# A change to a kernel

A Trainium2 kernel in raw Bass. Each change is traced through the code before it is run; then its result is given, and at the end why.

## The inputs

From the reference program:

~~~python
D_MODEL = 1024
BATCH = 1
SEQ = 128
DEPTH = 2
DEC_BATCH = 1
DEC_SEQ = 128
PAST_LEN = 128
GRID_W = 64
MIX_WIDTH = D_MODEL
HEAD_DIM = 64
ATT_WIDTH = MIX_WIDTH // 2
N_ATT_HEADS = ATT_WIDTH // HEAD_DIM
N_KV_HEADS = N_ATT_HEADS // 4
ML_WIDTH = MIX_WIDTH - ATT_WIDTH
N_ML_HEADS = 4
ML_HEAD_DIM = ML_WIDTH // N_ML_HEADS
MLSTM_CHUNK = 64
Q_BLOCK = 128
ROPE_BASE = 10000.0
N_EXPERTS = 16
N_EXPERT_GROUPS = 4
EXPERTS_PER_GROUP = N_EXPERTS // N_EXPERT_GROUPS
TOP_K = 2
D_EXPERT = 512
EPS = 1e-6
IN_WIDTHS = (ATT_WIDTH, N_KV_HEADS * HEAD_DIM, N_KV_HEADS * HEAD_DIM,
             ML_WIDTH, ML_WIDTH, ML_WIDTH, ML_WIDTH, 2 * N_ML_HEADS, 2 * N_ML_HEADS)
D_IN = sum(IN_WIDTHS)
kernel_name = 'hybrid_mlstm_gqa_grouped_moe_diffusion_step'
_drawn_inputs = setup_inputs
def setup_inputs(seed: int = 0) -> dict:
    key = jax.random.key(seed)
    ks = jax.random.split(key, 26)
    nrm = lambda k, shape, s=1.0: jax.random.normal(k, shape, jnp.float32) * s
    L = DEPTH
    return {
        'x_prompt': nrm(ks[0], (BATCH, SEQ, D_MODEL)),
        'x_sample': nrm(ks[1], (DEC_BATCH, DEC_SEQ, D_MODEL)),
        'c': nrm(ks[2], (DEC_BATCH, D_MODEL)),
        'cache_k': nrm(ks[3], (DEC_BATCH, L, PAST_LEN, N_KV_HEADS, HEAD_DIM)),
        'cache_v': nrm(ks[4], (DEC_BATCH, L, PAST_LEN, N_KV_HEADS, HEAD_DIM)),
        'state_C': nrm(ks[5], (DEC_BATCH, L, 2, N_ML_HEADS, ML_HEAD_DIM, ML_HEAD_DIM), 0.3),
        'state_n': nrm(ks[6], (DEC_BATCH, L, 2, N_ML_HEADS, ML_HEAD_DIM), 0.3),
        'state_m': nrm(ks[7], (DEC_BATCH, L, 2, N_ML_HEADS), 0.5),
        'c_ctx': nrm(ks[8], (D_MODEL,)),
        'w_mod': nrm(ks[9], (L, D_MODEL, 6 * D_MODEL), 0.5 * D_MODEL ** -0.5),
        'b_mod': nrm(ks[10], (L, 6 * D_MODEL), 0.02),
        'g_mix': 1.0 + nrm(ks[11], (L, D_MODEL), 0.1),
        'g_ffn': 1.0 + nrm(ks[12], (L, D_MODEL), 0.1),
        'w_in': nrm(ks[13], (L, D_MODEL, D_IN), D_MODEL ** -0.5),
        'b_igate': nrm(ks[14], (L, 2, N_ML_HEADS), 0.1),
        'b_fgate': jnp.linspace(3.0, 6.0, N_ML_HEADS, dtype=jnp.float32) + nrm(ks[15], (L, 2, N_ML_HEADS), 0.1),
        'g_q': 1.0 + nrm(ks[16], (L, HEAD_DIM), 0.1),
        'g_k': 1.0 + nrm(ks[17], (L, HEAD_DIM), 0.1),
        'g_mh': 1.0 + nrm(ks[18], (L, ML_WIDTH), 0.1),
        'w_out': nrm(ks[19], (L, MIX_WIDTH, D_MODEL), MIX_WIDTH ** -0.5),
        'w_router': nrm(ks[20], (D_MODEL, N_EXPERTS), D_MODEL ** -0.5),
        'b_router': nrm(ks[21], (N_EXPERTS,), 0.01),
        'w_e_gate': nrm(ks[22], (L, N_EXPERTS, D_MODEL, D_EXPERT), D_MODEL ** -0.5),
        'w_e_up': nrm(ks[23], (L, N_EXPERTS, D_MODEL, D_EXPERT), D_MODEL ** -0.5),
        'w_e_down': nrm(ks[24], (L, N_EXPERTS, D_EXPERT, D_MODEL), D_EXPERT ** -0.5),
    }
def setup_inputs(seed=0):
    import zlib
    import numpy as np
    out = dict(_drawn_inputs(seed))
    spreads = {}
    factors = {'g_q': 5.595, 'state_m': 2.681}
    for name, (base, spread) in spreads.items():
        noise = np.random.default_rng([zlib.crc32(name.encode()), seed]).standard_normal(out[name].shape)
        drawn = base * np.exp(spread * noise) if base else spread * noise
        out[name] = __import__('jax').numpy.asarray(drawn.astype(out[name].dtype))
    for name, factor in factors.items():
        out[name] = (out[name] * factor).astype(out[name].dtype)
    return out
~~~

## The kernel

This version passes the check below. Parts that the changes do not touch are left out, as marked.

~~~python
from collections import deque
from contextlib import ExitStack
import numpy as np
import concourse.bass as bass
from concourse import mybir
F32 = mybir.dt.float32
I32 = mybir.dt.int32
BF16 = mybir.dt.bfloat16
ALU = mybir.AluOpType
ACT = mybir.ActivationFunctionType
AX_X = mybir.AxisListType.X
P = 128
D = 1024
KD = D // P
DEPTH = 2
NB = 2
# ... lines 17 to 21 left out
MH = 4
MD = 128
ML = MH * MD
E = 16
# ... lines 26 to 32 left out
PAIRS = E // 2
QUADS = E // 4
# ... lines 35 to 40 left out
RING = 7
# ... lines 42 to 54 left out
def shape_constants():
    t = np.arange(P)
    out = np.zeros((P, C_END), np.float32)
# ... lines 58 to 66 left out
    out[:, C_IOTA:C_IOTA + P] = t[None, :] + 1
    out[:, C_TIE:C_TIE + 16] = np.where(np.arange(4)[None, :] < np.arange(4)[:, None], np.float32(0.0),
                                        np.finfo(np.float32).tiny).reshape(1, 16)
    for q in range(4):
        for e in range(NG):
            i, d, h = e // 8, e // 4 % 2, e % 4
            out[32 * q + e, C_SELG + 64 * i + 32 * d + h] = 1.0
            out[32 * q + e, C_SELR + e] = 1.0
    return out
SECTION_CHUNKS = {(l, s): (16 * s, 16) for l in range(DEPTH) for s in range(3)}
SECTION_CHUNKS[1, 2], SECTION_CHUNKS[1, 3] = (32, 8), (40, 8)
SECTION_CHUNKS[0, -1], SECTION_CHUNKS[0, 0] = (0, 8), (4, 8)
HALVED = ("mk", "mq", "mv")
def section_slots(l, s):
    return SECTION_CHUNKS[l, s][1] // 4
def section_reads(l, s, i):
    return sum(section_slots(*sec) - 1 for sec in SECTION_CHUNKS if sec < (l, s) and sec[1] != 1) + i
def last_section(l):
# ... lines 85 to 92 stand in the diff
    plan = {}
    def put(key, bank, signalled=True):
        plan[key] = (bank, uses[bank], fulls[bank])
        uses[bank] += 1
        fulls[bank] += signalled
    for l in range(DEPTH):
        put(("rows", l), 6)
    for r in range(4):
        put(("x", r), r)
    for s in (-1, 0):
        put(("modrow", 0, s), 7)
        put(("modcol", 0, s), 7)
    for l in range(DEPTH):
        rot = [0]
        def turn(key):
            put((key, l), rot[0] % 4)
            rot[0] += 1
        put((("ssq1part", 0), l), 5 if l == 0 else 1)
# ... lines 111 to 114 left out
        for g in PROJ:
            for b in range(NB):
                if l == 0 and g == "mv":
                    put((("mv", b), 0), 4 + b)
                else:
                    turn((g, b))
# ... lines 121 to 127 left out
        for b in range(NB):
            turn(("mkT", b))
        put(("modcol", l, 1), rot[0] % 4)
        rot[0] += 1
        for b in range(NB):
            turn(("ST", b))
# ... lines 134 to 139 left out
            att(k)
        for b in range(NB):
            for h in range(MH):
                if b == 1:
                    turn(("inter", h))
                turn(("num", b, h))
        for h in range(MH):
            turn(("C", h))
        turn("nT")
        for b in range(NB):
            turn(("mlT", b))
        for sec in later_sections(l)[1:]:
            put(("modrow", *sec), 7)
            put(("modcol", *sec), 7)
        for i in range(4):
            turn(("mix", i))
        put(("shiftdot", l), 5)
# ... lines 157 to 165 stand in the diff
        for i in range(4):
            put((("scat", i), l), 4 + i)
        for pair in range(PAIRS):
            put((("gate", pair), l), 1)
            put((("up", pair), l), 2)
            if pair % 2 == 1 and pair < PAIRS - 1:
                for i in range(4):
                    put((("gather", pair // 2 + 1, i), l), i % 2)
            put((("turn", pair), l), 3)
            put((("down", pair, 0), l), 3)
            put((("down", pair, 1), l), 2)
        for i in range(4):
            put((("y", i), l), 4 + i)
    for r in range(4):
        put(("out", r), r)
    return plan
PROJ = {"mk": (1280, 512), "mq": (768, 512), "mv": (1792, 512), "aq": (0, 512), "akv": (512, 256),
        "mo": (2304, 512)}
def weight_plan():
    order = deque(range(RING))
    last, uses = {}, {}
    plan = {}
    def put(key):
        slot = order.popleft()
        plan[key] = (slot, uses.get(slot, 0), last.get(slot))
# ... lines 191 to 207 stand in the diff
                put(("mod", *sec, i))
        for i in range(2):
            put(("out", l, i))
        for i in range(section_slots(*last_section(l))):
            put(("mod", *last_section(l), i))
        order = list(order)
        order = deque([*order[:l], *BESIDE, OVER, *order[l:]])
        for p in range(PAIRS):
            for i in range(6):
                put(("expert", l, p, i))
        order = deque(slot for slot in order if slot < RING)
    return plan
def build(nc, t):
    banks, weights = bank_plan(), weight_plan()
    with ExitStack() as ctx:
        def sem(name):
            return ctx.enter_context(nc.semaphore(name))
        def sb(name, shape, dt=F32, where=ctx):
            return where.enter_context(nc.sbuf_tensor(name, shape, dt))
        ps = [ctx.enter_context(nc.psum_tensor(f"ps{i}", [P, 512], F32)) for i in range(8)]
        ring = sb("ring", [P, RING, KD * WB])
# ... lines 229 to 233 left out
        cols = sb("cols", [P, DEPTH, ROWS_L])
        modc = sb("modc", [P, 2, MODC, NB])
        amp = sb("amp", [P, 2, 2, KD, NB])
        wg = sb("wg", [P, DEPTH * KD * NG + 16])
        wr = sb("wr", [P, KD, E])
        gbc = sb("gbc", [64, DEPTH, 2])
        gqk = sb("gqk", [P, DEPTH, 2, HD])
        brt = sb("brt", [P, E])
        m0 = sb("m0", [64, DEPTH, NB])
# ... lines 243 to 254 left out
        mnew = sb("mnew", [64, DEPTH])
        sdot = sb("sdot", [NB, E])
        zeros = sb("zeros", [P, 1], BF16)
        count_i = sb("count_i", [P, DEPTH], I32)
# ... lines 259 to 261 left out
        with ExitStack() as mixer:
# ... lines 263 to 265 left out
            mk = sb("mk", [P, NB, ML], where=mixer)
            kw = sb("kw", [P, 2, MH, MD], where=mixer)
            mv = sb("mv", [P, NB, MH, MD + 1], where=mixer)
# ... lines 269 to 287 left out
        on = qkr[:, :, 0:NQ * HD]
# ... lines 289 to 298 left out
        sq2 = xe
        h2 = lists
        htok = hT.ap().rearrange("p k t -> p (k t)").rearrange("p (b k c) -> p b k c", b=NB, k=KD)
        pick = lists[:, 0:4, :].rearrange("p k t -> p (k t)").rearrange("p (b e c) -> p b e c", b=NB, e=E)
# ... lines 303 to 306 left out
        awr = early[:, 0:(KD * NB + 1) * E]
# ... lines 308 to 313 left out
        xtok = ring[:, RING - 1, 0:NB * D].rearrange("p (b d) -> p b d", b=NB)
        otok = sq2[:, :, :].rearrange("p k t -> p (k t)").rearrange("p (b d) -> p b d", b=NB)
        rowsin = prob[0:ROWS_L, 0:DEPTH * P].rearrange("p (l c) -> p l c", l=DEPTH)
# ... lines 317 to 321 left out
        mod_read = sem("mod_read")
# ... lines 323 to 335 left out
        (spill_turn, spill_landed, spill_pick, spill_gathered, spill_in, spill_hidden, spill_exp, spill_silu,
         spill_act, spill_turned, spill_cols, spill_down, spill_back) = (
            [sem(f"{n}{l}") for l in range(DEPTH)] for n in (
# ... lines 339 to 343 left out
        sum_step = sem("sum_step")
# ... lines 345 to 348 left out
        def taken(eng, *keys):
            for key in keys:
                bank, n, _ = banks[key]
                eng.wait_ge(bank_read[bank], n + 1)
        def free(key):
            return bank_read[banks[key][0]]
        def mod_row(l, s):
            n = section_slots(l, s)
            return ring[:, weights["mod", l, s, n - 1][0], 0:n * P]
# ... lines 358 to 372 left out
        def slot_space(slot):
            if slot < RING:
                return ring[:, slot, :]
            return over[:, :] if slot == OVER else beside[:, slot - RING, :]
        def turned(p):
            return p % 2 if p < PAIRS - 2 else 0
        def out_rows(p):
            if p < PAIRS - 2:
# ... lines 381 to 384 left out
        def squares_before(l, which):
            return 8 * l + 4 * which - (l > 0 and which == 1)
        def heads_of(i):
            return range(4 * (i // 2) + i % 2, 4 * (i // 2) + 4, 2) if i < 4 else range(i - 4, NQ, 2)
        def per_col(ap, width):
            return ap.unsqueeze(len(ap.shape)).broadcast_to([*ap.shape, width])
        def repeat(ap, n):
            return ap.unsqueeze(1).broadcast_to([ap.shape[0], n, *ap.shape[1:]])
        block = ctx.enter_context(nc.Block())
        @block.sync
        def _(sp):
# ... lines 396 to 401 left out
            def expert_read(l, p, i):
                if i in (0, 2):
                    sp.wait_ge(first_read, 2 * PAIRS * l + 2 * p + i // 2 + 1)
                else:
                    full(sp, (("gate", p) if i == 1 else ("up", p) if i == 3 else ("down", p, 1), l))
            def was_read(key):
                if key[0] == "mod":
                    _, ml, ms, i = key
                    if ms == 1 and i < section_slots(ml, ms) - 1:
                        sp.wait_ge(sum_step, SUM_STEPS * ml + 2 * NB * (i + 1))
                    elif i < section_slots(ml, ms) - 1:
                        sp.wait_ge(mod_read, section_reads(ml, ms, i + 1))
                    else:
                        full(sp, ("modcol", ml, ms))
                elif key[0] == "out":
                    full(sp, (("mix", 2 * key[2] + 1), key[1]))
                elif key[0] == "expert":
                    expert_read(*key[1:])
                else:
                    full(sp, ((key[0], 1), key[1]))
            def load_section(l, s, *which):
                first, chunks = SECTION_CHUNKS[l, s]
                n = section_slots(l, s)
                k = KD // n
                for i in which or range(n):
                    load(("mod", l, s, i), w_mod[l, :, k * i:k * (i + 1), first * P:(first + chunks) * P], k=k)
            def load(key, src, width=WB, k=KD):
                slot, _, last = weights[key]
                if last is not None:
                    was_read(last)
                elif slot == RING - 1:
                    taken(sp, ("x", 0), ("x", 1), ("x", 2), ("x", 3))
                dst = ring[:, slot, 0:KD * width].rearrange("p (k n) -> p k n", k=k)
                sp.dma_start(dst, src).then_inc(slot_landed[slot], 16)
            sp.dma_start(condr[:, 0, :], t["c_ctx"].rearrange("(p k) -> p k", k=KD)).then_inc(cond_in, 16)
            sp.dma_start(condr[:, 1, :], t["c"][0].rearrange("(p k) -> p k", k=KD)).then_inc(cond_in, 16)
            sp.dma_start(cst[:, 0:P], t["constants"][:, 0:P]).then_inc(const_in, 16)
            for b, name in enumerate(("x_prompt", "x_sample")):
                sp.dma_start(xtok[:, b, :], t[name][0]).then_inc(x_in, 16)
# ... lines 441 to 448 stand in the diff
                c0, width = PROJ[g]
                sp.dma_start(ring[:, weights[g, 0][0], :].rearrange("p (k n) -> p k n", k=KD)[:, ks, :],
# ... lines 451 to 456 stand in the diff
                load_rows(g, slice(KD // 2, KD), slot_landed[weights[g, 0][0]])
            for l in range(DEPTH):
# ... lines 459 to 466 stand in the diff
                    load(("out", l, i), w_out[l, :, :, i * WB:(i + 1) * WB])
                load_section(*last_section(l))
                blocks = (w_gate, w_gate, w_up, w_up, w_down, w_down)
                for p in range(PAIRS):
                    parts = 2 if p == PAIRS - 1 else 1
                    for i, w in enumerate(blocks):
                        slot, _, last = weights["expert", l, p, i]
                        if last is not None:
                            was_read(last)
                        if last is None or last[1] < l:
                            if slot in BESIDE:
                                full(sp, ("o01", l))
                            elif slot == OVER:
                                full(sp, (("mlT", 1), l))
                                sp.wait_ge(state_out, 16 * STATE_OUTS * (l + 1))
                        if i < 4:
                            lo = KD // 2 * (i % 2)
                            sp.dma_start(slot_space(slot).rearrange("p (j k n) -> p j k n", j=2, k=KD // 2),
                                         w[l, 2 * p:2 * p + 2, :, lo:lo + KD // 2, :].rearrange("j p k n -> p j k n"))\
                                .then_inc(slot_landed[slot], 16)
                        else:
                            n = KF // parts
                            sp.dma_start(slot_space(slot).rearrange("p (k n) -> p k n", k=KF)[:, 0:n, :],
                                         w[l, 2 * p + i - 4, :, 0:n, :]).then_inc(slot_landed[slot], 16)
                for j in range(2):
                    slot = weights["expert", l, PAIRS - 1, 4 + j][0]
                    sp.dma_start(slot_space(slot).rearrange("p (k n) -> p k n", k=KF)[:, KF // 2:KF, :],
                                 w_down[l, 2 * PAIRS - 2 + j, :, KF // 2:KF, :]).then_inc(last_half, 16)
                with sp.If(largest(sp, l) > SLOTS):
                    for p in range(PAIRS - 2, PAIRS):
                        for i in range(6):
                            if weights["expert", l, p, i][0] in SPILL_SLOTS:
                                expert_read(l, p, i)
                    with sp.Fori(0, E) as e:
                        sp.wait_ge(spill_turn[l], SPILLS * e + 1)
                        for k, w in enumerate((w_gate, w_up, w_down)):
                            sp.dma_start(spill_weights(k).rearrange("p (k n) -> p k n", k=(KD, KD, KF)[k]),
                                         w[l, e]).then_inc(spill_landed[l], 16)
                    sp.wait_ge(spill_turn[l], SPILLS * E + 1)
            for half in range(2):
                for b, name in enumerate(("y_prompt", "y_sample")):
                    taken(sp, ("out", 2 * half + b))
                    c = slice(half * 512, half * 512 + 512)
                    sp.dma_start(t[name][0][:, c], otok[:, b, c]).then_inc(y_out, 16)
            sp.wait_ge(y_out, 16 * 2 * NB)
        @block.tensor
        def _(pe):
# ... lines 514 to 520 left out
            def landed(key):
                slot, n, _ = weights[key]
                pe.wait_ge(slot_landed[slot], 16 * (n + 1))
                return slot_space(slot)
            def section_rows(l, s, *which):
                n = section_slots(l, s)
                width, rows_in_slot = n * P, KD // n
                if 0 in which:
                    begin(("modrow", l, s))
                bank = ps[banks["modrow", l, s][0]]
                for i in which:
                    w = landed(("mod", l, s, i)).rearrange("p (k n) -> p k n", k=rows_in_slot)
                    for k in range(rows_in_slot):
                        c = NB * (rows_in_slot * i + k)
                        for g in range(4):
                            mm = pe.matmul(bank[32 * g:32 * g + 32, 0:width], cT[:, c:c + 32], w[:, k, g * width:(g + 1) * width],
                                           start=(c == 0), stop=(c == NB * (KD - 1)))
                    if i < n - 1:
                        mm.then_inc(mod_read, 1)
                    else:
                        done(("modrow", l, s), mm)
            def feature_rows(s, *which):
                bank = begin(("modrow", 0, s)) if 0 in which else ps[banks["modrow", 0, s][0]]
                for v in which:
                    w = landed(("mod", 0, s, v)).rearrange("p (k n) -> p k n", k=KD)
# ... lines 546 to 553 left out
            def section_columns(l, s):
                taken(pe, ("modrow", l, s))
                bank = begin(("modcol", l, s))
                for j in range(section_slots(l, s)):
                    mm = pe.transpose(bank[:, j * P:(j + 1) * P], mod_row(l, s)[:, j * P:(j + 1) * P], ident)
                done(("modcol", l, s), mm)
            def norm_sums(key, square, n, ks, first, last):
                if first:
                    begin(key)
                bank = ps[banks[key][0]]
                pe.wait_ge(square_a, n + ks[-1] // 2 + 1)
                for k in ks:
                    mm = pe.matmul(bank[:, 0:TOK], ones[:, :], square[:, k, :], start=first and k == ks[0],
                                   stop=last and k == ks[-1])
                if last:
                    done(key, mm)
            def norm_parts(l, b):
                key = (("ssq1part", b), l)
                bank = begin(key)
                for half in range(2):
                    if l > 0 and b == 1 and half == 1:
                        pe.wait_ge(square_v, l)
                    else:
                        pe.wait_ge(square_a, squares_before(l, 0) + 2 * b + half + 1)
# ... lines 578 to 586 left out
            def warm(key, n):
                begin(key)
                for _ in range(n):
                    pe.matmul(ps[banks[key][0]][:, :], zeros[:, :].broadcast_to([P, P]), zeros[:, :].broadcast_to([P, 512]), start=True, stop=True)
            def raw_logits(l, i):
# ... lines 592 to 596 left out
                for k in (2 * i, 2 * i + 1):
                    for b in range(NB):
                        q, c = 32 * (k % 4), (NB * k + b) * E
# ... lines 600 to 604 left out
            warm(("x", 0), 12)
# ... lines 606 to 614 left out
            pe.wait_ge(rows_in, 16 * ROW_LOADS * DEPTH)
            for l in range(DEPTH):
# ... lines 617 to 626 left out
            for l in range(DEPTH):
                if l == 0:
# ... lines 629 to 635 left out
                    warm((("mk", 0), l), 3)
                    section_columns(0, -1)
                    warm((("mk", 0), l), 3)
                    warm((("mk", 0), l), 3)
                else:
                    warm((("mk", 0), l), 4)
                    norm_parts(l, 0)
                    norm_total(l, 0)
                    warm((("mk", 0), l), 4)
                    norm_parts(l, 1)
                    warm((("mk", 0), l), 3)
                def block_of(g, ks):
# ... lines 648 to 650 left out
                    return slot_space(weights[g, l][0])
# ... lines 652 to 667 left out
                def project_turned(g, which, ks=range(KD)):
                    w = block_of(g, ks).rearrange("p (k n) -> p k n", k=KD)
                    for i in which:
                        bank = begin(((g, i), l)) if ks[0] == 0 else ps[banks[(g, i), l][0]]
                        if ks[0] == 0 and len(ks) < KD:
                            pe.matmul(bank[:, :], zeros[:, :].broadcast_to([P, P]), zeros[:, :].broadcast_to([P, 512]), start=True,
                                      stop=False, skip_group_check=True)
                        for j in range(2):
                            h = 2 * i + j
                            for k in ks:
                                mm = pe.matmul(bank[:, j * TOK:(j + 1) * TOK], w[:, k, h * MD:(h + 1) * MD], hT[:, k, :],
                                               start=(k == 0 and len(ks) == KD), stop=(k == KD - 1),
                                               skip_group_check=len(ks) < KD)
# ... lines 681 to 708 left out
                def max_rows():
                    for i in range(2):
                        for d in range(2):
                            begin((("mrow", d, i), l))
                        for j in range(2):
                            for d in range(2):
                                key, r, q = (("mrow", d, i), l), 32 * d + 2 * i + j, slice(32 * d, 32 * d + 32)
                                mm = pe.matmul(ps[banks[key][0]][:, j * TOK:(j + 1) * TOK], ident[q, r:r + 1].broadcast_to([32, P]),
# ... lines 717 to 719 left out
                if l == 0:
                    front, back = range(0, KD // 2), range(KD // 2, KD)
                    project("mk", fresh=True, ks=front)
                    project_turned("mq", range(NB), front)
                    feature_rows(0, 0, 1)
                    project("mv", (0,), ks=front)
                    section_columns(0, 0)
                    project("mv", (1,), ks=front)
                    project("mk", fresh=True, ks=back)
                    project_turned("mq", (0,), back)
                    gates()
                    project_turned("mq", (1,), back)
                    gate_rows()
                    project("mv", ks=back)
                else:
                    project("mk", fresh=True)
                    project_turned("mq", (0,))
                    gates()
                    project_turned("mq", (1,))
                    gate_rows()
                    project("mv")
# ... lines 741 to 743 left out
                project("akv")
                project("mo")
                section_sums(l, 1)
                for b in range(NB):
                    bank = begin((("mkT", b), l))
                    taken(pe, (("mk", b), l))
                    for h in range(MH):
                        mm = pe.transpose(bank[:, h * P:(h + 1) * P], mk[:, b, h * MD:(h + 1) * MD], ident)
                    done((("mkT", b), l), mm)
                section_columns(l, 1)
                def filling(*which):
                    for n in which:
                        at = (0, 2, 4, 5) if l == 0 else (0, 4)
                        if n in at:
                            section_rows(l, 2, at.index(n))
                filling(0)
                for b in range(NB):
                    bank = begin((("ST", b), l))
                    taken(pe, (("mkT", b), l), (("mq", 0), l), (("mq", 1), l))
# ... lines 763 to 786 left out
                def own(b, h):
                    bank = begin((("num", b, h), l))
                    for d in range(2):
                        mm = pe.matmul(bank[:, d * (MD + 1):(d + 1) * (MD + 1)], W[:, d, h, b, :], mv[:, b, h, :],
# ... lines 791 to 811 left out
                taken(pe, (("mv", 0), l), (("mv", 1), l), (("ST", 0), l))
# ... lines 813 to 849 left out
                taken(pe, (("akv", 0), l), (("akv", 1), l))
# ... lines 851 to 868 left out
                for h in range(MH):
                    bank = begin((("C", h), l))
                    for d in range(2):
                        mm = pe.matmul(bank[:, d * (MD + 1):(d + 1) * (MD + 1)], kw[:, d, h, :], mv[:, 0, h, :],
# ... lines 873 to 879 left out
                for k in range(KD):
                    mm = pe.matmul(bank[0:NB, 0:E], modc[:, l % 2, 3 * KD + k, :], wr[:, k, :], start=(k == 0), stop=(k == KD - 1))
# ... lines 882 to 886 left out
                    pe.wait_ge(ml_ready, NB * l + b + 1)
                    for h in range(MH):
                        mm = pe.transpose(bank[:, h * P:(h + 1) * P], og[:, b, h * MD:(h + 1) * MD], ident)
                    done((("mlT", b), l), mm)
                taken(pe, ("oT1", l), ("oT0", l))
                fill = last_section(l)
                for i in range(4):
                    w = landed(("out", l, i // 2)).rearrange("p (k n) -> p k n", k=KD)
                    bank = begin((("mix", i), l))
                    for j in range(2):
                        c = (2 * (i % 2) + j) * P
                        for k in range(KD):
                            if i == 0 and j == 0 and k == MH:
                                taken(pe, (("mlT", 0), l), (("mlT", 1), l))
                            mm = pe.matmul(bank[:, j * TOK:(j + 1) * TOK], w[:, k, c:c + P], cat[:, k, :],
                                           start=(k == 0), stop=(k == KD - 1))
                    done((("mix", i), l), mm)
                    if i == 0:
# ... lines 905 to 925 stand in the diff
                    if b == 1:
                        pe.wait_ge(h_p, HP_STEPS * l + (4, 6)[half])
                    if i != 2:
                        pe.wait_ge(h_a, HA_STEPS * l + 8 + (4, 8, None, 10)[i])
                    turned_rows = bank[:, :].rearrange("p (k q) -> p q k", k=KD)
                    for k in range(4):
                        mm = pe.transpose(turned_rows[:, 16 * k:16 * k + 16, :], h2[:, 4 * half + k, b * P:(b + 1) * P],
                                          ident.rearrange("p (q k) -> p q k", k=KD))
# ... lines 934 to 946 stand in the diff
                pe.matmul(bank[:, 0:E], keep[:, 0, :], m[0], start=True, stop=True)
                pe.matmul(bank[:, E:2 * E], keep[:, 0, :], m[1], start=True, stop=True)
                for b in range(NB):
                    mm = pe.matmul(bank[:, (2 + b) * E:(3 + b) * E], ones[:, :], m[b], start=True, stop=True)
                done(("pos", l), mm)
                token_rows(2)
                token_rows(1)
                token_rows(3)
                section_columns(*fill)
                warm((("scat", 0), l), 3)
                def gather(q, *which):
                    for i in which:
                        bank = begin((("gather", q, i), l))
                        for k in range(2):
                            for b in range(NB):
                                c = b * TOK + k * P
                                mm = pe.matmul(bank[:, c:c + P], htok[:, b, 2 * i + k, :],
# ... lines 964 to 981 left out
                def turn_hidden(p):
                    taken(pe, (("up", p), l))
                    bank = begin((("turn", p), l))
# ... lines 985 to 987 left out
                    done((("turn", p), l), mm)
                def down(p):
                    w = [landed(("expert", l, p, 4 + j)).rearrange("p (k n) -> p k n", k=KF) for j in range(2)]
                    taken(pe, (("turn", p), l))
                    for part in range(2 if p == PAIRS - 1 else 1):
                        ks = range(2 * part, 2 * part + 2) if p == PAIRS - 1 else range(KF)
# ... lines 994 to 1008 left out
                def scatter_quad(q, lo, hi):
                    for dj in range(lo, hi):
                        if dj % 4 == 0:
                            taken(pe, (("down", 2 * q + 1, dj // 4), l))
                        for b in range(NB):
                            pe.matmul(sums(b, dj), ye[:, b, dj * P:(dj + 1) * P], scat[:, q, b * P:(b + 1) * P],
                                      start=False, stop=False, skip_group_check=True)
                def scatter_pair(p, lo, hi):
                    for dj in range(lo, hi):
                        if dj % 4 == 0:
                            taken(pe, (("down", p, dj // 4), l))
                        for b in range(NB):
                            r = slice(PLACES * b, PLACES * b + PLACES)
                            mm = pe.matmul(sums(b, dj), ye[r, p % 2, dj * P:(dj + 1) * P], scat[r, p // 2, p % 2 * P:(p % 2 + 1) * P],
                                           start=False, stop=False, skip_group_check=True)
                            if p == PAIRS - 1 and dj % 4 == 3:
                                done((("y", 2 * b + dj // 4), l), mm)
# ... lines 1026 to 1038 left out
                def clear_sums():
                    for i in range(4):
                        taken(pe, (("scat", i), l))
                        begin((("y", i), l))
                        pe.matmul(ps[4 + i][:, :], zeros[:, :].broadcast_to([P, P]), zeros[:, :].broadcast_to([P, 512]), start=True, stop=False,
                                  skip_group_check=True)
                limit = []
                def pair(p):
# ... lines 1047 to 1052 left out
                    elif p == PAIRS - 1:
                        scatter_pair(p - 1, 0, 4)
# ... lines 1055 to 1059 left out
                    if p == PAIRS - 1:
                        scatter_pair(p - 1, 4, KD)
# ... lines 1062 to 1070 left out
                taken(pe, *[(("tok", i), l) for i in range(4)])
                gather(0, 0, 1, 2, 3)
                for p in range(PAIRS):
                    pair(p)
                def spill(e, c):
# ... lines 1076 to 1090 left out
                                           start=(k == 0), stop=(k == KD - 1))
                    mm.then_inc(spill_hidden[l], 1)
                    pe.wait_ge(spill_act[l], n)
                    for k in range(KF):
                        mm = pe.matmul(ps[1][:, k * PLACES:(k + 1) * PLACES], hid[0:PLACES, k, :], ident[0:PLACES, 0:PLACES],
                                       start=True, stop=True)
                    mm.then_inc(spill_turned[l], 1)
                    pe.wait_ge(spill_cols[l], n)
                    w = spill_weights(2).rearrange("p (k n) -> p k n", k=KF)
                    for half in range(2):
                        for k in range(KF):
                            mm = pe.matmul(ps[half][0:PLACES, :], shid[:, k, :], w[:, k, half * 512:(half + 1) * 512],
                                           start=(k == 0), stop=(k == KF - 1))
                    mm.then_inc(spill_down[l], 1)
                    pe.wait_ge(spill_back[l], n)
                    for dj in range(KD):
                        for b in range(NB):
                            r = slice(SLOTS * b, SLOTS * b + SLOTS)
# ... lines 1109 to 1123 stand in the diff
                bank = begin(("out", r))
                for k in range(4):
                    mm = pe.transpose(bank[:, k * P:(k + 1) * P], xT[:, 4 * half + k, b * P:(b + 1) * P], ident)
                done(("out", r), mm)
        @block.scalar
        def _(act):
            note, settle, step = stepper(act, act_step)
            act.preload_act_table_set("natural_log_exp_and_others")
            for l in range(DEPTH):
                act.dma_start(rowsin[0:MODC, l, :], t["b_mod"][l].rearrange("(k c) -> k c", c=P)).then_inc(rows_in, 16)
                act.dma_start(rowsin[A_GMIX:A_GFFN, l, :], t["g_mix"][l].rearrange("(k c) -> k c", c=P)).then_inc(rows_in, 16)
                act.dma_start(rowsin[A_GFFN:A_GMH, l, :], t["g_ffn"][l].rearrange("(k c) -> k c", c=P)).then_inc(rows_in, 16)
                act.dma_start(rowsin[A_GMH:A_N0, l, :], t["g_mh"][l].rearrange("(k c) -> k c", c=P)).then_inc(rows_in, 16)
                act.dma_start(rowsin[A_N0:ROWS_L, l, :], t["state_n"][0, l].rearrange("a h c -> (a h) c")).then_inc(rows_in, 16)
            act.wait_ge(cond_in, 32)
            act.activation(conde, condr, ACT.Exp, scale=-1.0).then_inc(cond_exp, 1)
            for r in range(4):
                b, half = r // 2, r % 2
# ... lines 1142 to 1145 left out
            def section_row(l, s):
                key = ("modrow", l, s)
                bank = full(act, key)
                act.activation(mod_row(l, s), bank[:, 0:section_slots(l, s) * P], ACT.Copy).then_inc(free(key), 1)
# ... lines 1150 to 1156 left out
            def squares_mid(l):
                for i in range(4):
                    taken(act, (("mix", i), l))
                    act.activation(sq2[:, 2 * i:2 * i + 2, :], xT[:, 2 * i:2 * i + 2, :], ACT.Square).then_inc(square_a, 1)
# ... lines 1161 to 1170 left out
            def root_mid(l):
                key = ("ssq2", l)
# ... lines 1173 to 1178 left out
            for l in range(DEPTH):
# ... lines 1180 to 1208 left out
                for b in range(NB):
                    key = (("mk", b), l)
                    bank = full(act, key)
                    act.activation(mk[:, b, :], bank[:, :], ACT.Copy, scale=float(MD) ** -0.5).then_inc(free(key), 1)
# ... lines 1213 to 1231 left out
                for b in range(NB):
                    key = (("mv", b), l)
                    bank = full(act, key)
                    act.activation(mv[:, b, :, 0:MD], bank[:, :].rearrange("p (h e) -> p h e", h=MH), ACT.Copy).then_inc(free(key), 1)
# ... lines 1236 to 1246 left out
                for b in range(NB):
                    key = (("mo", b), l)
# ... lines 1249 to 1326 left out
                bank = full(act, ("router", l))
                for b in range(NB):
                    ins = act.activation(rt[:, R_E, b * E:(b + 1) * E], bank[:, b * E:(b + 1) * E], ACT.Exp,
                                         bias=rt[:, R_X, b:b + 1])
                ins.then_inc(logit_exp, 1)
                modulate(l, 1, sq2, 0, range(KD))
                act.wait_ge(xr_ready, XR_STEPS * l + 6)
                modulate(l, 1, sq2, 1, (6, 7))
                section_row(*last_section(l))
                for i in (2, 1, 3):
                    key = (("tok", i), l)
# ... lines 1338 to 1346 left out
                def pair(p):
# ... lines 1348 to 1358 left out
                    key = (("turn", p), l)
# ... lines 1360 to 1369 left out
                for p in range(PAIRS):
# ... lines 1371 to 1373 left out
                with act.If(count > SLOTS):
                    with act.Fori(1, SPILLS * E + 1) as n:
# ... lines 1376 to 1382 left out
        def _(dve):
            note, settle, step = stepper(dve, dve_step)
            dve.memset(ones[:, :], 1.0).then_inc(ones_set, 1)
            dve.memset(zeros[:, :], 0.0).then_inc(ones_set, 1)
# ... lines 1387 to 1390 left out
            dve.memset(wg[:, DEPTH * KD * NG:], 0.0).then_inc(ones_set, 1)
# ... lines 1392 to 1397 left out
            for l in range(DEPTH):
                bank = full(dve, ("rows", l))
                dve.tensor_copy(cols[:, l, :], bank[:, 0:ROWS_L]).then_inc(free(("rows", l)), 1)
            taken(dve, ("rows", DEPTH - 1))
            def modulation_columns(l, s):
# ... lines 1403 to 1405 left out
                span, n = slice(first, first + chunks), section_slots(l, s)
# ... lines 1407 to 1471 left out
            def add_experts(l):
                for i in range(4) if l + 1 < DEPTH else (0, 2, 1, 3):
# ... lines 1474 to 1481 left out
            for l in range(DEPTH):
# ... lines 1483 to 1485 left out
                dve.memset(mv[:, :, :, MD:MD + 1], 1.0)
                def section_sums(l, s, which):
                    for i in which:
                        slot, n, _ = weights["mod", l, s, i]
                        dve.wait_ge(slot_landed[slot], 16 * (n + 1))
                        w = slot_space(slot).rearrange("p (k n) -> p k n", k=2)
# ... lines 1492 to 1503 left out
                section_sums(l, 1, SUM_TURNS[l][0])
# ... lines 1505 to 1535 left out
                for i in range(2):
                    key = (("mq", i), l)
# ... lines 1538 to 1540 left out
                section_sums(l, 1, SUM_TURNS[l][1])
# ... lines 1542 to 1557 left out
                section_sums(l, 1, SUM_TURNS[l][2])
                for b in range(NB):
                    key = (("akv", b), l)
# ... lines 1561 to 1685 left out
                dve.tensor_copy(sdot[:, :], bank[0:NB, 0:E]).then_inc(free(key), 1)
# ... lines 1687 to 1689 left out
                dve.memset(awr[:, KD * NB * E:], 0.0)
                dve.tensor_tensor(awr[:, 0:KD * NB * E].rearrange("p (k b e) -> p k b e", k=KD, b=NB),
                                  per_col(amp[:, l % 2, 1, :, :], E),
                                  wr[:, :, :].unsqueeze(2).broadcast_to([P, KD, NB, E]), ALU.mult).then_inc(awr_ready, 1)
                residual(l, "mix", 2, (0, 1, 2))
                dve.wait_ge(square_a, squares_before(l, 1) + 3)
                step(dve.tensor_tensor(sq2[:, 0:2, :], sq2[:, 0:2, :], sq2[:, 2:4, :], ALU.add))
                step(dve.tensor_tensor(sq2[:, 0:2, :], sq2[:, 0:2, :], sq2[:, 4:6, :], ALU.add))
                dve.tensor_tensor(sq2[:, 0, :], sq2[:, 0, :], sq2[:, 1, :], ALU.add).then_inc(part_ready, 1)
                residual(l, "mix", 2, (3,))
                def r(i, lo=0, hi=2 * E):
# ... lines 1701 to 1703 left out
                taken(dve, ("ssq2", l))
# ... lines 1705 to 1708 left out
                scaled(sq2, 0, 0, KD)
                scaled(sq2, 1, 0, 4)
                key = ("router", l)
                bank = full(dve, key)
                dve.tensor_reduce(r(R_X, 0, 2), bank[:, 0:2 * E].rearrange("p (b e) -> p b e", b=NB), AX_X, ALU.max,
                                  negate=True).then_inc(logit_max, 1)
                scaled(sq2, 1, 4, KD)
# ... lines 1716 to 1719 left out
                step(dve.tensor_tensor(beb(R_E), beb(R_E), per_col(r(R_X, 4, 6), E), ALU.mult))
                step(dve.tensor_tensor(beb(R_SEL), beb(R_E), repeat(brt[:, :], NB), ALU.add))
                def ranks(dst, src, n):
                    v = src.rearrange("p (n i) -> p n i", i=4)
                    other = v.unsqueeze(2).broadcast_to([P, n, 4, 4])
                    mine = v.unsqueeze(3).broadcast_to([P, n, 4, 4])
# ... lines 1726 to 1737 left out
                key = (("tok", 0), l)
# ... lines 1739 to 1742 left out
                step(dve.scalar_tensor_tensor(r(R_POS), bank[:, 0:2 * E], 0.0, r(R_MASK), ALU.add, ALU.mult))
                def chosen(lo, hi):
                    iota = cst[:, C_IOTA:C_IOTA + SLOTS].unsqueeze(1).unsqueeze(1).broadcast_to([P, NB, hi - lo, SLOTS])
                    return dve.tensor_tensor(pick[:, :, lo:hi, :], iota, per_col(beb(R_POS)[:, :, lo:hi], SLOTS), ALU.is_equal)
                full(dve, (("tok", 2), l))
                chosen(0, 4).then_inc(pick_ready, 1)
                chosen(4, E).then_inc(pick_ready, 1)
                key = ("pos", l)
                step(dve.tensor_reduce(r(R_X, 8, 9), bank[:, 2 * E:4 * E], AX_X, ALU.max))
# ... lines 1752 to 1755 left out
                dve.tensor_tensor(beb(R_G), beb(R_W), per_col(r(R_X, 6, 8), E), ALU.mult).then_inc(gates_ready, 1)
                modulation_columns(*last_section(l))
                def pair(p):
                    n = 3 * PAIRS * l
                    dve.wait_ge(silu_exp, p + (PAIRS * l + 1))
# ... lines 1761 to 1780 left out
                for p in range(PAIRS):
# ... lines 1782 to 1784 left out
                def spill(e, c):
                    n = SPILLS * e + c + 1
                    dve.wait_ge(spill_turn[l], n)
                    for b in range(NB):
                        one = rt[:, R_POS, bass.ds(e + b * E, 1)].broadcast_to([P, SLOTS])
# ... lines 1790 to 1794 left out
                    for b in range(NB):
                        one = rt[:, R_G, bass.ds(e + b * E, 1)].broadcast_to([P, SLOTS])
# ... lines 1797 to 1816 left out
                with dve.If(count > SLOTS):
                    dve.sem_inc(spill_turn[l], 1)
                    with dve.Fori(0, E) as e:
                        with dve.Fori(0, SPILLS) as c:
                            spill(e, c)
                    dve.wait_ge(spill_turn[l], SPILLS * E + 1)
# ... lines 1823 to 1826 left out
        def _(pool):
# ... lines 1828 to 1838 left out
            pool.wait_ge(slot_landed[weights["mk", 0][0]], 16)
            for l in range(DEPTH):
# ... lines 1841 to 1855 left out
            for l in range(DEPTH):
                if l == 0:
                    pool.wait_ge(gate_in, 16 * GATE_LOADS)
                for b in range(NB):
                    taken(pool, (("aq", b), l), (("akv", b), l))
# ... lines 1861 to 1865 left out
                for b in range(NB):
                    taken(pool, (("mo", b), l))
# ... lines 1868 to 1870 left out
                taken(pool, ("scanT", l), (("mk", 0), l))
                for d in range(2):
                    pool.tensor_tensor(kw[:, d, :, :], mk[:, 0, :].rearrange("p (h e) -> p h e", h=MH),
# ... lines 1874 to 1876 left out
                if l + 1 < DEPTH:
# ... lines 1878 to 1887 left out
                for k in range(6):
                    pool.tensor_scalar(h2[:, k, P:2 * P], sq2[:, k, P:2 * P], amp[:, l % 2, 1, k, 1:2],
# ... lines 1890 to 1894 left out
                full(pool, (("tok", 3), l))
                pool.tensor_tensor(gpick[:, :, 0, :].rearrange("p q (e c) -> p q e c", e=4),
                                   pick[:, 0, :, :].rearrange("p (q e) c -> p q e c", e=4),
                                   per_col(rt[:, R_G, 0:E].rearrange("p (q e) -> p q e", e=4), SLOTS), ALU.mult)
                for h in range(2):
                    one = pick[:, 1, :, :].rearrange("p (q h e) c -> p q h e c", h=2, e=2)[:, :, 1 - h]
                    g = rt[:, R_G, E:2 * E].rearrange("p (q h e) -> p q h e", h=2, e=2)[:, :, 1 - h]
# ... lines 1902 to 1904 left out
            pool.wait_ge(kv_out, 32 * DEPTH)
# ... lines 1906 to 1908 left out
_OUTS = [("y_prompt", (1, P, D)), ("y_sample", (1, P, D)), ("new_cache_k", (1, DEPTH, P, NKV, HD)),
         ("new_cache_v", (1, DEPTH, P, NKV, HD)), ("new_state_C", (1, DEPTH, 2, MH, MD, MD)),
         ("new_state_n", (1, DEPTH, 2, MH, MD)), ("new_state_m", (1, DEPTH, 2, MH))]
# ... lines 1912 to 1925 left out
~~~

## The check

Each version is built for the chip and then run in the instruction-level simulator with its race detector on. The run must end, and the outputs must be finite and agree with the reference within bounds. A version can fail by a data race, a semaphore race, a deadlock, NaN or inf, wrong values, a read of memory that it has not written, or a refusal by the build. The simulator fills memory that was never written with NaN and refuses most reads of bytes that still belong to an earlier tile.

## Change 1, to the kernel above

~~~diff
--- before.py
+++ after.py
@@ -85,8 +85,8 @@
     return later_sections(l)[-1]
 def later_sections(l):
     return [(l, 1), (l, 2), (l + 1, 0) if l + 1 < DEPTH else (l, 3)]
-BETWEEN = {"mk": (0,), "mq": (1, 2), "mv": (3,)}
-SUM_TURNS = (((0, 1), (2,), (3,)), ((0, 1, 2), (3,), ()))
+BETWEEN = ({"akv": (0, 1), "mo": (2, 3)}, {"mk": (0,), "mq": (1, 2), "mv": (3,)})
+SUM_TURNS = (((0,), (1, 2), (3,)), ((0, 1, 2), (3,), ()))
 def bank_plan():
     uses = [0] * 8
     fulls = [0] * 8
@@ -157,9 +157,9 @@
         put(("ssq2", l), 6)
         for b in range(NB):
             put((("logits", b), l), 4 + b)
+        turn("router")
         for i in range(4):
             turn(("tok", i))
-        put(("router", l), 6)
         put(("pos", l), 6)
         for i, bank in enumerate((0, 3, 1, 2)):
             put((("gather", 0, i), l), bank)
@@ -191,17 +191,16 @@
         uses[slot] = uses.get(slot, 0) + 1
         last[slot] = key
         order.append(slot)
-    for i in range(section_slots(0, -1)):
-        put(("mod", 0, -1, i))
+    for s in (-1, 0):
+        for i in range(section_slots(0, s)):
+            put(("mod", 0, s, i))
     for g in HALVED:
         put((g, 0))
-    for i in range(section_slots(0, 0)):
-        put(("mod", 0, 0, i))
     for l in range(DEPTH):
         for g in PROJ:
             if l > 0 or g not in HALVED:
                 put((g, l))
-            for i in BETWEEN.get(g, ()):
+            for i in BETWEEN[l].get(g, ()):
                 put(("mod", l, 1, i))
         for sec in later_sections(l)[1:-1]:
             for i in range(section_slots(*sec)):
@@ -441,8 +440,6 @@
             def load_features(s):
                 for i in range(section_slots(0, s)):
                     slot, _, _ = weights["mod", 0, s, i]
-                    if slot == RING - 1:
-                        taken(sp, ("x", 0), ("x", 1), ("x", 2), ("x", 3))
                     c = KD * P * i + WB * (s + 1)
                     sp.dma_start(ring[:, slot, :].rearrange("p (k n) -> p k n", k=KD), w_mod[0, :, :, c:c + WB]).then_inc(slot_landed[slot], 16)
             def load_rows(g, ks, landed):
@@ -451,6 +448,8 @@
                              w_in[0, :, ks, c0:c0 + width]).then_inc(landed, 16)
             load_features(-1)
             for g, landed in zip(HALVED, front_in):
+                if weights[g, 0][0] == RING - 1:
+                    taken(sp, ("x", 0), ("x", 1), ("x", 2), ("x", 3))
                 load_rows(g, slice(0, KD // 2), landed)
             load_features(0)
             for g in HALVED:
@@ -459,8 +458,8 @@
                 for g, (c0, width) in PROJ.items():
                     if l > 0 or g not in HALVED:
                         load((g, l), w_in[l, :, :, c0:c0 + width], width)
-                    if g in BETWEEN:
-                        load_section(l, 1, *BETWEEN[g])
+                    if g in BETWEEN[l]:
+                        load_section(l, 1, *BETWEEN[l][g])
                 for sec in later_sections(l)[1:-1]:
                     load_section(*sec)
                 for i in range(2):
@@ -905,21 +904,27 @@
                         section_columns(l, 2)
                     else:
                         raw_logits(l, i - 1)
-                section_rows(*fill, 0)
                 pe.wait_ge(part_ready, l + 1)
                 norm_sums(("ssq2", l), sq2, squares_before(l, 1), (0,), True, False)
+                norm_sums(("ssq2", l), sq2, squares_before(l, 1), (6, 7), False, True)
                 raw_logits(l, 3)
-                norm_sums(("ssq2", l), sq2, squares_before(l, 1), (6, 7), False, True)
-                section_rows(*fill, 1)
                 bank = begin(("router", l))
+                pe.matmul(bank[:, 0:2 * E], zeros[:, :].broadcast_to([P, P]), zeros[:, :].broadcast_to([P, 2 * E]), start=True, stop=False,
+                          skip_group_check=True)
                 pe.wait_ge(sdot_ready, l + 1)
                 for b in range(NB):
                     pe.matmul(bank[:, b * E:(b + 1) * E], ident[0:NB, b:b + 1].broadcast_to([NB, P]), sdot[:, :],
-                              start=True, stop=False)
+                              start=False, stop=False, skip_group_check=True)
+                if l + 1 < DEPTH:
+                    section_rows(*fill, 0)
+                else:
+                    warm((("tok", 0), l), 3)
+                for b in range(NB):
                     taken(pe, (("logits", b), l))
                     mm = pe.matmul(bank[:, b * E:(b + 1) * E], lr[:, b * P:(b + 1) * P], cst[:, C_SELR:C_SELR + E],
-                                   start=False, stop=True)
+                                   start=False, stop=(b == NB - 1), skip_group_check=True)
                 done(("router", l), mm)
+                section_rows(*fill, 1 if l + 1 < DEPTH else 0)
                 def token_rows(i):
                     b, half = i // 2, i % 2
                     bank = begin((("tok", i), l))
@@ -934,13 +939,8 @@
                     done((("tok", i), l), mm)
                 if l + 1 < DEPTH:
                     section_rows(*fill, 2)
-                else:
-                    warm((("tok", 3), l), 9)
                 token_rows(0)
-                if l + 1 < DEPTH:
-                    section_rows(*fill, 3)
-                else:
-                    warm((("tok", 3), l), 4)
+                section_rows(*fill, section_slots(*fill) - 1)
                 bank = begin(("pos", l))
                 pe.wait_ge(mask_ready, l + 1)
                 m = [rt[:, R_MASK, b * E:(b + 1) * E] for b in range(NB)]
@@ -1109,15 +1109,12 @@
                             mm = pe.matmul(sums(b, dj), ye[r, 0, dj * P:(dj + 1) * P], sscat[r, :],
                                            start=False, stop=False, skip_group_check=True)
                     mm.then_inc(spill_turn[l], 1)
-                if l + 1 < DEPTH:
-                    scatter_pair(PAIRS - 1, 0, KD)
                 with pe.If(limit[0] > SLOTS):
                     taken(pe, (("down", PAIRS - 1, 0), l), (("down", PAIRS - 1, 1), l))
                     with pe.Fori(0, E) as e:
                         with pe.Fori(0, SPILLS) as c:
                             spill(e, c)
-                if l + 1 == DEPTH:
-                    scatter_pair(PAIRS - 1, 0, KD)
+                scatter_pair(PAIRS - 1, 0, KD)
             for r in range(4):
                 b, half = r % 2, r // 2
                 taken(pe, (("y", 2 * b + half), DEPTH - 1))
~~~

### Trace

1. Hunks in order.
 - `BETWEEN` becomes per layer, and `SUM_TURNS[0]` becomes `((0,), (1, 2), (3,))`. These set ring slots, SP's load order and DVE's order for section (l,1).
 - Bank plan: `router` leaves bank 6 for the rotation, ahead of `tok`.
 - Weight plan: (0,-1) and (0,0) come first, then mk, mq, mv. `BETWEEN[l]` is used.
 - SP: the wait on the x banks moves from `load_features` to the front-half loop. `BETWEEN[l]` is used in the loads.
 - PE router part: `ssq2` closes before `raw_logits(l, 3)`. A zero matmul opens the router bank, section rows move, and warm keys change.
 - PE end of layer: `scatter_pair(PAIRS - 1, 0, KD)` always follows the spill block.

2. Ring slots, from `order = deque(range(RING))`. (0,-1) has 8 chunks and so 2 slots: 0, 1. (0,0) takes 2, 3. mk, mq, mv take 4, 5, 6. Then aq 0, akv 1, mod(0,1,0) 2, (0,1,1) 3, mo 4, (0,1,2) 5, (0,1,3) 6. The SP calls for layer 0 give the same order: aq, akv, sections 0 and 1, mo, sections 2 and 3. Plan and loads agree.

3. Slot 6 holds `xtok`. Is it overwritten early? Only mv's front half writes it first, after the added `taken(sp, ("x", 0), ..., ("x", 3))`. mv's back half follows on SP after that wait. Sections (0,0) in slots 2 and 3 touch no x bytes, so their dropped wait is not needed. The x loads are issued before the wait, so SP is not waiting for its own later DMA.

4. Landing counts. Front halves increment `front_in`. The back half gives `slot_landed` 16 for slots 4, 5, 6, and n=0 asks for 16. Slots 2 and 3 get one DMA each. The Pool wait on mk names its slot through `weights`. The counts hold.

5. Reuse waits in layer 0. aq waits mod_read ≥ 1. akv waits for modcol(0,-1). (0,1,0) has last = mod(0,0,0), so it waits mod_read ≥ `section_reads(0,0,1)` = 1+1 = 2. (0,1,1) waits for modcol(0,0). mo waits for mk 1, (0,1,2) for mq 1, (0,1,3) for mv 1.

6. Can DVE block PE in a ring? `feature_rows(0, 0, 1)` is s=0 with which=(0,1), issued after mk and mq front halves. DVE turn 0 now needs (0,1,0), whose load needs that matmul, which needs the front half of `hT`. DVE's share of `hT` must stand before turn 0. Lines 1483-1485 and 1505-1535 are left out, so this order cannot be read. The printed part shows no reverse edge.

7. Turn 1 (1,2) follows the mq copies on DVE. It needs modcol(0,0), mk 1 and mq 1 full. PE issues `section_columns(0, 0)` before the back halves, and mq 1 before `gate_rows()`, so they need nothing from DVE after turn 1. Turn 2 needs mv 1 full. PE's `project("mv", ks=back)` comes after `gate_rows()`, whose DVE inputs are in unprinted lines before or after turn 2. Printed later DVE work is akv, which PE issues after mv. No cycle in view.

8. Later slots. (0,2,0..3) take 0..3, with last aq, akv, (0,1,0), (0,1,1). The last one waits sum_step ≥ 8. out0 takes 4 (last mo), out1 takes 5 (sum_step ≥ 12), (1,0,0) takes 6 (modcol(0,1)). (1,0,1) takes slot 0 and waits mod_read ≥ 1+1+1 = 3, met by `filling(0)`. PE reads all four (0,2) blocks before the out blocks end, and SP loads them in that order. The number of puts is unchanged, so layer 1 and expert slots stay the same.

9. `mod_row(0,1)` is now slot 6 and `mod_row(0,0)` slot 3. Their successors, (1,0,0) and (0,1,1), both wait `full` of the modcol. No overwrite.

10. Router bank. After mix 0..3, router takes mix 0's bank, tok 0..2 take the banks of mix 1..3, and tok 3 takes router's. PE issue order is router, tok 0, 2, 1, 3, so each bank follows plan order. tok 3's `begin` waits for router's release. That release is in left-out lines, but pos needed it on bank 6 before, and `free(key)` resolves through `banks`. pos on bank 6 now follows ssq2, which is released by its reader.

11. Warm on `("tok", 0)` at l=1 writes mix 1's bank after `begin`. DVE's `residual(l, "mix", 2, (0, 1, 2))` releases it without needing router. It is not tok 0's data yet, and `token_rows(0)` overwrites it.

12. Accumulation in router. The zero matmul has start=True over columns 0:32: it clears the bank's bits, writes zero and sets the bits. The Trainium skill's PSUM page says a later matmul without the flag then adds. Both sdot terms and both lr terms use start=False, so b=1 no longer clears b=0. The sum is 0 + sdot + lr for each b. The old form was sound only because b=0 ended before b=1 began; the new interleaving, with start=False on all four matmuls, relies on the zero opener and has it. bf16 `zeros` broadcasts for both operands are legal, since `clear_sums` has the same operand form. `done` sits on the last matmul and matmuls complete in program order.

13. Section rows. l=0: n=4, calls 0, 1, 2, then `section_slots(*fill) - 1` = 3. l=1: (1,3) has 8 chunks, n=2, calls 0 and then 1. Every index is covered once and `begin` is on 0. Only bank 7 is written, different from router's. `section_columns(*fill)` comes after `token_rows(3)`. ACT reaches `section_row` after its modulates, which need router but not the last rows, and `token_rows(0)` needs those modulates only. No cycle.

14. Expert loads wait for fill's mod_read, now later. Between them PE waits on part_ready, square_a, sdot_ready, logits and h steps, none an expert load.

15. `norm_sums` (6,7) before `raw_logits(l, 3)`. Sums stay in one group (0 first, 7 last) on bank 6, while logits use banks 4 and 5. ssq2's completion formerly implied the raw logits were done reading. Now the printed lines do not show that DVE's `scaled(sq2, ...)` and Pool's h2 writes wait for them. Is a raw-logits operand overwritten? DVE writes `sq2`, Pool writes `h2 = lists`. `awr` is in `early`, whose allocation is left out, as are the matmuls at 592-604. No printed alias joins them.

16. Last scatter. `scatter_pair(7)` reads `ye[r, 1, ...]` and `scat[r, 3, ...]`. Spill uses `ye[r, 0]` and `sscat`. It also emits `done(("y", ...))`, so at l=0 the y banks are now signalled after the spill sums, the order layer 1 had. Spill waits on its own semaphores and on down 7, in no printed line on y. SP releases after `SPILLS * E + 1`, independent of the scatter.

17. Weighing: slots, banks, counts and accumulation close on printed lines. Two places stay open through left-out text: DVE turn 0 against `hT` (a deadlock if wrong) and raw logits against later writers (a race). Neither shows a fault. The riskiest new access is mv's front half over `xtok` in slot 6, closed by the added `taken(sp, ("x", 0), ...)`. The forecast is a pass.

Verdict before the run: it passes the check (chance of passing: 77 in 100).

### Result

The version passed the check. It also gave the right result on a Trainium2 chip.

## Why change 1 passed

A near version failed with a data race:

~~~text
RaceCondition: Single-core race (core 0)
WRITE(ring) without proper synchronization with prior op READ(ring) which is DVE instruction #34, but this WRITE is only synchronized with DVE instructions through #29. The current op is SDMA packets on HWDGE queue of SP (qSPDynamicHW) engines 0,1,2,3,4,5,6,7,8,9,10,11,12,13,14,15 (#19 on engine 0).
[cut]
~~~

From that version to this one:

~~~diff
--- before.py
+++ after.py
@@ -459,5 +459,6 @@
                     if l > 0 or g not in HALVED:
                         load((g, l), w_in[l, :, :, c0:c0 + width], width)
-                    load_section(l, 1, *BETWEEN[l].get(g, ()))
+                    if g in BETWEEN[l]:
+                        load_section(l, 1, *BETWEEN[l][g])
                 for sec in later_sections(l)[1:-1]:
                     load_section(*sec)
~~~

The easiest place to break was the SP loop that loads section (l,1). `load_section` runs `for i in which or range(n)`, so an empty `which` means every block. `BETWEEN[l]` now lacks keys for some blocks, and `if g in BETWEEN[l]:` keeps those from calling it. This rule comes from the code.

The near version called `load_section(l, 1, *BETWEEN[l].get(g, ()))`. In layer 0, mk, mq, mv and aq would each load all four blocks: 16 extra DMAs before akv's planned ones. Each repeat reuses the same `last`. A repeat of block 0 into slot 2 therefore waits only for mod_read ≥ 2, a PE count, and not for DVE's `section_sums`, which reads that slot. The message reports such a pair: an SP-queue WRITE(ring) against DVE READ #34, ordered only through #29. The exact block is likely block 0. Counted from 0 over the printed SP DMAs, #19 is the first repeat, the one made after mq.

In the passing version each block is loaded once, and its slot's next load waits on `sum_step` or on `full` of the modcol. The router interleaving holds through the zero opener and `start=False` on all four later matmuls.

The trace in hindsight. The forecast was right. Steps 2, 5 and 8 decided it: one load per planned block, each with a wait for the previous reader. Their slots and the counts 2, 3, 8 and 12 recount correctly, as does the router bank turn in steps 10 and 12. Step 2 went past the guard `if g in BETWEEN[l]:` without naming it or the `which or range(n)` default, the trap that the near version met, and step 17 ranked the `xtok` write as riskiest instead. Steps 6, 7, 10, 15 and 16 leaned on left-out lines. The pass settles, in the simulator, the deadlock doubt of step 6 and the raw-logits doubt of step 15; the chip run gave the right result.

To carry over. When a table that drives optional loads loses keys, check what the loader does with an empty selection: `which or range(n)` turns "none" into "all", and the repeated writes wait only for the slot's old reader.
